# A change to a kernel

A Trainium2 kernel in raw Bass. Each change is traced through the code before it is run; then its result is given, and at the end why.

## The inputs

From the reference program:

~~~python
D_MODEL = 2048
BATCH = 1
SEQ = 256
DEPTH = 1
CHUNK = 64
N_MIXERS = 2
N_RWKV = (DEPTH + N_MIXERS - 1) // N_MIXERS
N_MAMBA = DEPTH // N_MIXERS
RWKV_HEAD = 64
RWKV_HEADS = D_MODEL // RWKV_HEAD
LORA_DECAY = 96
LORA_ICLR = 96
LORA_VALUE = 64
LORA_GATE = 256
GN_EPS = 64e-5
SSM_INNER = 2 * D_MODEL
SSM_HEAD = 64
SSM_HEADS = SSM_INNER // SSM_HEAD
SSM_GROUPS = 8
SSM_HPG = SSM_HEADS // SSM_GROUPS
SSM_STATE = 128
SSM_CONV = 4
SSM_BC = SSM_GROUPS * SSM_STATE
SSM_CONV_DIM = SSM_INNER + 2 * SSM_BC
SSM_PROJ = SSM_INNER + SSM_CONV_DIM + SSM_HEADS
FFN_HIDDEN = 5504
FFN_CONV = 3
RMS_EPS = 1e-6
N_MOD = 6
PLE_DIM = 256
ATTN_WIDTH = D_MODEL // 2
CONV_WIDTH = D_MODEL - ATTN_WIDTH
HEAD_DIM = 64
N_Q_HEADS = ATTN_WIDTH // HEAD_DIM
N_KV_HEADS = 4
GQA_GROUP = N_Q_HEADS // N_KV_HEADS
KV_WIDTH = N_KV_HEADS * HEAD_DIM
WINDOW = 128
BLOCK = 128
ROT_DIM = HEAD_DIM // 4
ROPE_THETA = 500000.0
CONV_K = 3
CONV_GROUPS = 16
EPS = 1e-6
NEG_INF = -1e30
def setup_inputs(seed=0):
    out = dict(first_inputs(seed))
    for name, value in second_inputs(seed + 1).items():
        if name != "x":
            out[name + "_2"] = value
    return out
def setup_inputs(seed=0):
    import zlib
    import numpy as np
    out = dict(_drawn_inputs(seed))
    spreads = {}
    factors = {'rwkv_w1': 4.282,
     'rwkv_w2': 4.278,
     'rwkv_a0': 3.441,
     'rwkv_ln_b': 8.0,
     'ffn_conv_b': 8.0,
     'norm_gain_2': 4.23,
     'q_norm_gain_2': 200.0,
     'k_norm_gain_2': 200.0,
     'attn_sinks_2': 64.0,
     'ple_gate_norm_gain_2': 198.5,
     'b_ple_gate_2': 200.0,
     'ple_norm_gain_2': 200.0,
     'w_ple_gate_2': 2.954}
    for name, (base, spread) in spreads.items():
        noise = np.random.default_rng([zlib.crc32(name.encode()), seed]).standard_normal(out[name].shape)
        drawn = base * np.exp(spread * noise) if base else spread * noise
        out[name] = jnp.asarray(drawn.astype(out[name].dtype))
    for name, factor in factors.items():
        out[name] = (out[name] * factor).astype(out[name].dtype)
    return out
~~~

## The kernel

This version passes the check below. Parts that the changes do not touch are left out, as marked.

~~~python
from contextlib import ExitStack
import numpy as np
import concourse.bass as bass
from concourse import mybir
F32 = mybir.dt.float32
F32R = mybir.dt.float32r
ACT = mybir.ActivationFunctionType
ALU = mybir.AluOpType
AX_X = mybir.AxisListType.X
D = 2048
S = 256
P = 128
NT = D // P
TT = S // P
CH = 64
NCH = S // CH
HD = 64
NH = D // HD
LORA = 96
FF = 5504
# ... lines 21 to 32 stand in the diff
          ("zo", NT, NT, 2 * NT, 1), ("pg", NT, NT, 2 * NT, 1)]
UNITS = {p[0]: p[1] for p in PHASES}
UNIT, TILE, STEP, HALF, PART = {}, {}, {}, {}, {}
HALF_STEPS = []
_u = _t = _s = _h = _p = 0
for _name, _nu, _nt, _ns, _split in PHASES:
    UNIT[_name], TILE[_name], STEP[_name], HALF[_name], PART[_name] = _u, _t, _s, _h, _p
# ... lines 40 to 43 left out
PARAM_COLS = [("ada_b", 96), ("ada_t", 96), ("n_mix_pre", NT), ("n_mix_post", NT), ("n_ffn_pre", NT),
# ... lines 45 to 56 left out
PCOL, NPARAM = columns(PARAM_COLS)
CCOL, NCONST = columns(CONST_COLS)
# ... lines 59 to 89 left out
class Chain:
    def __init__(self, eng, sem):
        self.eng, self.sem, self.n, self.it, self.per = eng, sem, 0, None, 0
    def add(self, ins):
        self.n += 1
        ins.then_inc(self.sem, 1)
# ... lines 96 to 100 left out
    def loop(self, n, per, first=0):
        with self.eng.Fori(first, n) as it:
            start = self.n
            self.it, self.per, self.n = it, per, start - first * per
            yield it
            assert self.n - start == per - first * per, (self.n, start, per)
        self.it, self.n = None, start + (n - first) * per
def build(nc, t, out, stage=99, dbg=None):
    with ExitStack() as ctx:
        def sb(name, shape):
            return ctx.enter_context(nc.sbuf_tensor(name, shape, F32))
        def sem(name):
            return ctx.enter_context(nc.semaphore(name))
        def param(name, i=None, n=1):
            a, b = PCOL[name]
            return prm[:, a:b] if i is None else prm[:, a + i:a + i + n]
        def param_at(name, off, i):
            return prm[:, bass.ds(PCOL[name][0] + off + i, 1)]
        def const(name):
            return cst[:, slice(*CCOL[name])]
        ring = sb("ring", [P, RING, 2048])
        prm = sb("prm", [P, NPARAM])
        cst = sb("cst", [P, NCONST])
        mod = sb("mod", [P, 96])
        omu = sb("omu", [P, 6 * NT])
        sc1 = sb("sc1", [P, NT])
        res_gate = sb("res_gate", [P, 2 * NT])
        sums = sb("sums", [P, 12])
# ... lines 129 to 134 left out
        sg = sb("sg", [P, 2, S])
# ... lines 136 to 142 left out
        mixb = place("mixb", 0, [P, NT, S])
        cum = place("cum", 16, [P, NT, S])
# ... lines 145 to 147 left out
        cb = place("cb", 112, [P, D])
        h = place("h", 120, [P, NT, S])
        mixa = place("mixa", 136, [P, NT, S])
# ... lines 151 to 171 left out
        ps = ctx.enter_context(nc.psum_tensor("ps", [P, 8, 512], F32))
        ld_c = sem("ld_c")
        ld_par = sem("ld_par")
        ld_x = sem("ld_x")
        ld_p = sem("ld_p")
        e_rdy = sem("e_rdy")
# ... lines 178 to 184 stand in the diff
        ada_used = sem("ada_used")
        mod_rdy = sem("mod_rdy")
        silu_c = sem("silu_c")
        dve_own = sem("dve_own")
        mix_a = sem("mix_a")
        mix_b = sem("mix_b")
        h_rdy = sem("h_rdy")
        xn_rdy = sem("xn_rdy")
        x0_rdy = sem("x0_rdy")
# ... lines 194 to 200 stand in the diff
        rms_rec = sem("rms_rec")
        sq_acc = sem("sq_acc")
        lora_act = sem("lora_act")
        cum_rdy = sem("cum_rdy")
# ... lines 205 to 270 left out
        part = px[:].rearrange("p n t -> p (n t)")[:, 0:4 * S].rearrange("p (b s) -> p b s", b=4)
        bk_f, ar_f = bk_t[:], ar_t[:]
        bk = bk_f.rearrange("p (i c a t) -> p i c a t", i=NT, c=NCH, a=2)
        ar = ar_f.rearrange("p (i c a t) -> p i c a t", i=NT, c=NCH, a=2)
        bkv = bk_f.rearrange("p (n a t) -> p n a t", a=2, t=CH)
        arv = ar_f.rearrange("p (n a t) -> p n a t", a=2, t=CH)
        yc = h
        xr = mixa
        esum = tmp[:, 2 * S:3 * S]
        def new_heads(k):
            return () if not 2 <= k <= 10 else (0, 1) if k == 2 else (k - 1,)
        def two_heads(k):
# ... lines 283 to 290 stand in the diff
        gs = mixb[:].rearrange("p i s -> p (i s)").rearrange("p (n t) -> p n t", t=P)
        flat_h = h[:].rearrange("p i s -> p (i s)")
        bkt = flat_h[:, 0:2048].rearrange("p (i m) -> p i m", m=P)
        tt_ = flat_h[0:CH, 2048:4096].rearrange("p (n t) -> p n t", t=CH)
        flat_c = cum[:].rearrange("p i s -> p (i s)")
        rr = flat_c[0:CH, 0:2048]
        uv = flat_c[:, 2048:4096]
        rkr = zb[:, 0:4096].rearrange("p (i s) -> p i s", s=S)
        pair = zb[:, 0:4096].rearrange("p (t s) -> p t s", s=CH)
        pair_2 = zb[:].rearrange("p (b m) -> p b m", b=2)
        st = tmp[:].rearrange("p (i v) -> p i v", v=HD)
        gab = mixb[0:CH].rearrange("p i s -> p (i s)").rearrange("p (n t) -> p n t", t=CH // 2)
        gab4 = gab.rearrange("p (c i e) t -> p c i e t", c=NCH, e=2)
        gs4 = gs.rearrange("p (i e) t -> p i e t", e=2)
        gn_rt, gn_rs, gn_bon = (tmp[0:NH, n * S:(n + 1) * S] for n in range(3))
        heads = uv[0:NH, :]
        def split64(a):
            return a.rearrange("p (c t) -> p c t", t=CH)
        def bk_tile(i, a):
            return bkv[:, bass.ds(i * NCH, NCH), a, :]
# ... lines 311 to 329 stand in the diff
            for name, nu, _, ns, split in PHASES:
                for k in range(nu):
                    released[UNIT[name] + k] = (w_lo, HALF[name] + 2 * k + 2) if split else \
                        (ada_used, ADA_REST + k + 1) if name == "ada" else (pe_step, STEP[name] + (k + 1) * ns // nu)
            def stream(name, src, n, split=True):
                b = UNIT[name]
                rounds = n // RING
                for k in range(RING):
                    if b + k >= RING:
                        sp.wait_ge(*released[b + k - RING])
                    load(b + k, src[k], 2048)
                if rounds > 1:
                    with sp.Fori(1, rounds) as it:
                        for k in range(RING):
                            if name == "ada":
                                sp.wait_ge(ada_used, it * RING + (ADA_REST + k + 1 - RING))
                            elif split:
                                sp.wait_ge(w_lo, it * (2 * RING) + (HALF[name] + 2 * (k - RING) + 2))
                            else:
                                sp.wait_ge(pe_step, it * RING + (STEP[name] + k + 1 - RING))
                            load(b + k, src[bass.ds(it * RING + k, 1)].rearrange("o p n -> (o p) n"), 2048)
                for k in range(rounds * RING, n):
                    sp.wait_ge(*released[b + k - RING])
                    load(b + k, src[k], 2048)
            def few(name, srcs):
                b = UNIT[name]
                for k, src in enumerate(srcs):
# ... lines 357 to 368 stand in the diff
            few("g2", [t["g2"][k] for k in range(2)])
            stream("wo", t["wo"], NT)
            stream("fi", t["fi"], 2 * FT)
            b = UNIT["fo"]
            for r in range(2):
                def body(it):
                    for k in range(12):
                        if r == 0:
                            sp.wait_ge(*released[b + k - RING])
                        else:
                            sp.wait_ge(w_lo, it * 24 + (HALF["fo"] + 2 * (k - RING) + 2))
                        lo = 2048 * (k % 3)
                        w = min(2048, FT * P - lo)
                        src = t["fo"][k // 3] if r == 0 else \
# ... lines 383 to 389 left out
            sp.wait_ge(pe_step, STEP["wo"])
            sp.dma_start(pt[:].rearrange("p i s -> p (i s)"), t["p"]).then_inc(ld_p, 16)
# ... lines 392 to 397 left out
            for a, b in zip(cuts, cuts[1:]):
                sp.wait_ge(x_done, 2 * NT + b)
                sp.dma_start(out[:, a * S:b * S], xr[:, a:b, :].rearrange("p i s -> p (i s)")).then_inc(st_out, 16)
            sp.wait_ge(st_out, 16 * (len(cuts) - 1))
        @block.gpsimd
        def _(pool):
# ... lines 404 to 412 stand in the diff
                with pool.Fori(1, (hi - lo) // n) as it:
# ... lines 414 to 420 stand in the diff
            for q in range(4):
                pool.wait_ge(rexp, q + 1)
                r4 = arv[:, 16 * q:16 * q + 16, 1, :]
                nc.gpsimd.tensor_tensor(r4, r4, px[:, :, 1:CH + 1], ALU.mult).then_inc(ar_rdy, 1)
            def scale_y(k, y):
                pool.wait_ge(rms_rec, k + 1)
# ... lines 427 to 429 left out
            for i in range(NT):
                pool.wait_ge(tile_free, TILE["wo"] + i + 1)
                if i:
                    pool.wait_ge(sq_acc, i)
                    nc.gpsimd.tensor_tensor(sq_sum[:], sq_sum[:], mixb[:, i, :], ALU.add).then_inc(sq_acc, 1)
                else:
                    nc.gpsimd.tensor_copy(sq_sum[:], mixb[:, 0, :]).then_inc(sq_acc, 1)
            scale_y(1, lambda q: cum[:, 4 * q:4 * q + 4, :])
            pool.wait_ge(rms_rec, 3)
            for q in (2, 3):
                nc.gpsimd.tensor_tensor(h[:, 4 * q:4 * q + 4, :], xr[:, 4 * q:4 * q + 4, :],
                                        rms_rs.unsqueeze(1).to_broadcast([P, 4, S]), ALU.mult).then_inc(xn_pool, 1)
            pool.wait_ge(x_spill, 16)
            pool.wait_ge(pe_step, STEP["fo"])
# ... lines 444 to 447 left out
            for i in range(NT):
                pool.wait_ge(tile_free, TILE["fo"] + i + 1)
# ... lines 450 to 478 left out
        def _(pe):
            mm = nc.tensor.matmul
# ... lines 481 to 492 left out
            def unit_in(u, it=None, rounds=1):
                v = 16 * (u // RING + 1)
                pe.wait_ge(landed[u % RING], v if it is None else it * (16 * rounds) + v)
            def bank_free(tile, it=None, per=BANKS):
                if tile >= BANKS:
                    pe.wait_ge(tile_free, tile + 1 - BANKS if it is None else it * per + (tile + 1 - BANKS))
            def k_tiles(w, act, bank, n=NT, m=P):
                for k in range(n):
                    last = mm(ps[0:m, bank, 0:S], w[:, k * m:(k + 1) * m], act[:, k, :],
                              start=k == 0, stop=k == n - 1)
                return last
            def project(name, act, n, first=0):
                u0, t0 = UNIT[name], TILE[name]
                def one(k, it):
                    unit_in(u0 + k, it)
                    bank_free(t0 + k, it)
                    k_tiles(ring[:, (u0 + k) % RING], act, (t0 + k) % BANKS).then_inc(pe_step, 1)
                for k in range(first, -(-first // 4) * 4):
                    one(k, None)
                with pe.Fori(-(-first // 4), n // 4) as it:
                    for k in range(4):
                        one(k, it)
# ... lines 515 to 527 left out
            def project_split(name, x2, n, between=None, x_rdy=()):
                def one(k, it):
                    bank_free(TILE[name] + k, it)
                    for x in range(2):
# ... lines 532 to 534 left out
                        split_tiles(slot, 8, x2, 8 * x, (TILE[name] + k) % BANKS, x == 0, x == 1).then_inc(pe_step, 1)
# ... lines 536 to 544 left out
            def lora_out(name, width, kt, act, per_unit):
                for k in range(NT):
# ... lines 547 to 555 left out
                    m.then_inc(pe_step, 1)
# ... lines 557 to 560 left out
            def spread_pair(val, at_col, bank, col):
                for e in range(2):
                    m = mm(ps[e * HD:(e + 1) * HD, bank, col:col + P],
                           val[:, at_col + e:at_col + e + 1].to_broadcast([P, HD]), ident, start=True, stop=True)
                return m
            def keep_clock(n, bank):
                for _ in range(n):
# ... lines 568 to 604 stand in the diff
                    pe.wait_ge(hs_used, q - 3)
# ... lines 606 to 612 stand in the diff
            for half in range(2):
                for g in range(8):
                    if g >= 4 or half:
                        if g < 4:
# ... lines 617 to 631 left out
            pe.wait_ge(mix_b, 6 * NT)
            project("v", mixb, NT)
            pe.wait_ge(ar_rdy, 5)
            pe.wait_ge(tile_free, TILE["g2"])
            pe.wait_ge(inv_rdy, 1)
            for c in range(NCH):
# ... lines 638 to 675 left out
                if c:
                    pe.wait_ge(c_r, 2 * c)
                    pe.wait_ge(e_s, c)
                    for hh in range(NH):
                        i, b = hh // 2, HD * (hh % 2)
                        m = mm(r_at(hh), ar[b:b + HD, i, c, 0, :], st[b:b + HD, i, :], start=False, stop=True,
                               skip_group_check=True)
# ... lines 683 to 745 left out
            pe.wait_ge(tile_free, TILE["wo"])
            project_split("wo", tiles_of(y_pair), NT, x_rdy=((y_lo, 2), (y_lo, 4)))
            rms(1, None, NT)
            rms(2, mixb)
            project_split("fi", tiles_of(x_pair), 2 * FT, x_rdy=((x_lo, 2), (x_lo, 4)))
# ... lines 751 to 760 left out
            x2 = tiles_of(x_pair)
# ... lines 762 to 784 left out
            def scores(n):
# ... lines 786 to 791 left out
                bank = 4 + n % 4
# ... lines 793 to 866 left out
        def _(act):
            A = nc.scalar.activation
            def at_tile(buf, i):
                return buf[:, bass.ds(i, 1), :].rearrange("p o s -> p (o s)")
            def bank(t):
                return ps[:, t % BANKS, 0:S]
# ... lines 873 to 882 left out
            def mix(name):
                m = MIX[name]
                with act.Fori(0, NT // 4) as it:
                    for k in range(4):
                        i = it * 4 + k
                        A(at_tile(MIX_BUF[name], i), at_tile(h, i), ACT.Identity,
                          scale=omu[:, bass.ds(i + m * NT, 1)]).then_inc(mix_a, 1)
# ... lines 890 to 911 left out
            def evac_split(name, n, ops, after, between=None):
                per = phase[name][1] // phase[name][2]
                def one(k, it, last=False):
# ... lines 915 to 919 left out
                    if k or it is not None:
                        ops(k - 1 if it is None else it * 4 + (k - 1), join_in(name, k - 1, it)).then_inc(tile_free, 1)
# ... lines 922 to 936 left out
                ops(n - 1, join_in(name, n - 1)).then_inc(tile_free, 1)
            def evac(name, n, ops):
                _, nu, nt, ns, split = phase[name]
                s0, t0, q, per = STEP[name], TILE[name], ns // nt, nu // nt
                def one(k, it, last=False):
                    act.wait_ge(pe_step, s0 + q * (k + 1) if it is None else it * (4 * q) + (s0 + q * (k + 1)))
                    ops(k if it is None else it * 4 + k, bank(t0 + k)).then_inc(tile_free, 1)
                rounds = n // 4 - split
                if rounds > 1:
                    with act.Fori(0, rounds) as it:
                        for k in range(4):
                            one(k, it)
                else:
                    rounds = 0
                for k in range(rounds * 4, n):
                    one(k, None, k == n - 1)
            act.wait_ge(ld_c, 16)
            A(cb[:], cb[:], ACT.Silu).then_inc(silu_c, 1)
            act.wait_ge(ld_par, 32)
# ... lines 956 to 991 stand in the diff
            act.wait_ge(hs_sum, 1)
            def r_tile(k, it=None):
                act.wait_ge(pe_step, STEP["r"] + k + 1 if it is None else it * 4 + (STEP["r"] + k + 1))
                i = k if it is None else it * 4 + k
                A(ar_tile(i, 1), split64(bank(TILE["r"] + k)), ACT.Copy).then_inc(tile_free, 1)
            for q in range(4):
# ... lines 998 to 1001 left out
                A(tmp[:], c4, ACT.Exp, scale=E05).then_inc(pw_rdy, 1)
                act.wait_ge(pw_rdy, q + 1)
                A(pend[:, 4 * q:4 * q + 4, :].rearrange("p i c -> p (i c)"), px[:, :, CH], ACT.Copy)
                for k in range(4):
                    i = 4 * q + k
                    last = A(split64(mixb[:, i, :]), bk[:, i, :, 0, :], ACT.Identity, scale=param("k_a", i), bias=oka[:, i:i + 1])
                last.then_inc(kf_rdy, 1)
                for k in range(2 * q, 2 * q + 2):
                    r_tile(k)
            for half in range(2):
                for g in range(4):
                    act.wait_ge(gab_tr, 4 * half + g + 1)
                    A(pair[:, 32 * half + 8 * g:32 * half + 8 * g + 8, :].rearrange("p t s -> p (t s)"),
                      ps[:, 4 + g, :], ACT.Copy).then_inc(pair_rdy, 1)
# ... lines 1016 to 1019 left out
            for q in range(4):
                act.wait_ge(ar_rdy, q + 1)
                A(px[:, :, 1:CH + 1], split64(flat_c[:, 1024 * q:1024 * (q + 1)]), ACT.Exp, scale=-E05).then_inc(rexp, 1)
            evac("v", NT, lambda i, b: A(at_tile(mixa, i), b, ACT.Copy))
            act.wait_ge(ar_rdy, 5)
            for c in range(NCH):
                act.wait_ge(c_v, c + 1)
                A(uv[CH:P, :], ps[0:CH, 0:4, :].rearrange("p b n -> p (b n)"), ACT.Copy).then_inc(e_v, 1)
# ... lines 1028 to 1054 left out
            act.wait_ge(tile_free, TILE["wo"])
# ... lines 1056 to 1073 left out
            def conv_pair(j, it, k0):
                for e in range(2):
# ... lines 1076 to 1086 left out
                    A(tmp[:, (k % 4) * S:(k % 4 + 1) * S], join_in("fi", k, it), ACT.Identity,
                      scale=param_at("fcw", 4 * FT, kk), bias=param_at("fcb", 0, kk)).then_inc(cv_act, 1)
# ... lines 1089 to 1120 left out
            for k in range(12):
# ... lines 1122 to 1130 left out
                if k == 11:
                    act.wait_ge(at["sum"], 1)
                    A(rt[:].rearrange("p (a n) -> p a n", a=2)[:, :, 0:20],
                      ps[:, 4, 0:64].rearrange("p (a n) -> p a n", a=2)[:, :, 0:20], ACT.Sqrt, scale=1.0 / HD,
                      bias=const("eps")[:, 0:1]).then_inc(at["root"], 1)
# ... lines 1136 to 1146 left out
            def exps(n):
                row = prob[:, n, :]
                A(row[:, 0:P], row[:, 0:P], ACT.Exp, bias=nmax[:, n:n + 1], accum_out=den[:, n:n + 1])
                A(row[:, P:3 * P], row[:, P:3 * P], ACT.Exp, bias=nmax[:, QH + n:QH + n + 1],
                      accum_out=den[:, QH + n:QH + n + 1])
# ... lines 1152 to 1208 left out
            def gate(k):
                if k >= 4:
                    act.wait_ge(x_done, 2 * NT + k - 3)
                A(tmp[:, (k % 4) * S:(k % 4 + 1) * S], join_in("pg", k), ACT.Sigmoid,
                  bias=param("b_gate", k)).then_inc(tile_free, 1)
# ... lines 1214 to 1226 left out
        def _(dve):
            V = nc.vector
            own = Chain(dve, dve_own)
            def at_tile(buf, i):
                return buf[:, bass.ds(i, 1), :].rearrange("p o s -> p (o s)")
            def ada(part):
                lo, hi, n = ADA_PARTS[part]
                for it in own.loop((hi - lo) // n, 1):
                    for j in range(n):
                        dve.wait_ge(ld_ada[part][j], it * 16 + 16)
                        w = ada_slot(part, j)
                        V.tensor_tensor_reduce(out=w, in0=w, in1=cb[:], scale=1.0, scalar=0.0, op0=ALU.mult,
                                               op1=ALU.add, accum_out=sums[:, j:j + 1]).then_inc(ada_used, 1)
                    dve.wait_ge(ada_used, it * n + (lo + n))
                    own(V.tensor_copy(mod[:, bass.ds(it * n + lo, n)], sums[:, 0:n]))
                own(V.tensor_tensor(mod[:, lo:hi], mod[:, lo:hi], prm[:, lo:hi], ALU.add))
            def mix(name, n):
                m, buf = MIX[name], MIX_BUF[name]
                with dve.Fori(0, NT // 4) as it:
                    for k in range(4):
                        i = it * 4 + k
                        dve.wait_ge(mix_a, it * 4 + (n * NT + k + 1))
                        d = at_tile(buf, i)[:, 1:S]
                        V.scalar_tensor_tensor(d, at_tile(h, i)[:, 0:S - 1], param_at("mu", m * NT, i), d,
                                               ALU.mult, ALU.add).then_inc(mix_b, 1)
# ... lines 1252 to 1287 left out
            def rec(k):
                dve.wait_ge(rms_root, k + 1)
                V.reciprocal(rms_rs, rms_rt).then_inc(rms_rec, 1)
                dve.wait_ge(rms_rec, k + 1)
            def residual(k, y, x):
                rec(k)
                done = 0 if k == 1 else 1
                for q in range(4):
                    if q < 2:
                        V.tensor_tensor(y(q), y(q), rms_rs.unsqueeze(1).to_broadcast([P, 4, S]), ALU.mult).then_inc(sprd, 1)
# ... lines 1298 to 1319 left out
            def rec_scale(k):
                dve.wait_ge(rms_root, k + 1)
                V.reciprocal(sq_sum[:], rms_rt).then_inc(rms_rec, 1)
                dve.wait_ge(rms_rec, k + 1)
            dve.wait_ge(ld_par, 32)
            own.add(V.tensor_scalar(omu[:], param("mu"), -1.0, 1.0, ALU.mult, ALU.add))
# ... lines 1326 to 1377 stand in the diff
            dve.wait_ge(hs_root, 1)
            V.reciprocal(rs[:], rt[:]).then_inc(hs_rec, 1)
            for b in range(8):
                dve.wait_ge(hs_bc, b + 1)
                d = arv[:, 8 * b:8 * b + 8, 0, :]
                V.tensor_tensor(d, d, split64(ps[:, 4 + b % 4, :]), ALU.mult).then_inc(hs_used, 1)
            dve.wait_ge(hs_used, 8)
            for q in range(4):
# ... lines 1386 to 1392 left out
                V.tensor_tensor(bkv[:, n, 0, :], bkv[:, n, 0, :], split64(tmp[:]), ALU.mult).then_inc(bk_rdy, 1)
            HC = CH // 2
            for half in range(2):
                mask = const("gmask")[0:CH, half * HC:(half + 1) * HC].unsqueeze(1).to_broadcast([CH, 16, HC])
                if half:
                    dve.wait_ge(gab_tr, 4)
                for g in range(8):
# ... lines 1400 to 1406 stand in the diff
            ta = pair_2[:, :, 0:HC * CH].rearrange("p b (t s) -> p b t s", s=CH)
            for r in range(1, HC):
                cuts = [(0, r, wide)] if r < 16 else [(0, r // 2, wide), (r // 2, r, tmp[:])]
                rooms = [room[:, 0:2 * (hi - lo) * (r - lo)].rearrange("p (b j s) -> p b j s", b=2, s=r - lo)
                         for lo, hi, room in cuts]
                for (lo, hi, _), o in zip(cuts, rooms):
# ... lines 1413 to 1428 left out
            for g in range(0, HC, 8):
                step = min(HC, 2048 // (8 * (HC - g)) // 8 * 8)
                for a in range(0, HC, step):
                    product(z, a21, t1, (a, a + step), (g, g + 8), (g, HC))
            for g in range(8, HC + 8, 8):
                step = min(HC, 2048 // (8 * g) // 8 * 8)
# ... lines 1435 to 1487 left out
                    V.tensor_tensor(yc[:, i, :], yc[:, i, :], ps[:, (TILE["g2"] + i) % BANKS, 0:S], ALU.mult).then_inc(tile_free, 1)
# ... lines 1489 to 1499 left out
                    split_x(yc, yhi, ylo, tile_free, TILE["g2"], y_lo, [(q - 3) // 2])
            y_end(7)
            split_x(yc, yhi, ylo, tile_free, TILE["g2"], y_lo, [3])
# ... lines 1503 to 1559 left out
            for k in range(12):
                if k:
                    lo_part("zk", k + 1) if k < 11 else lo_part("zg", 0)
                if k == 0:
                    first = add_part("zk", 0)
# ... lines 1565 to 1578 left out
            def masked(n):
                dve.wait_ge(at["sc"], n + 1)
                for a, b, o in ((0, P, n), (P, 3 * P, QH + n)):
                    m = V.tensor_tensor_reduce(out=prob[:, n, a:b], in0=ps[:, 4 + n % 4, a:b], in1=const("amask")[:, a:b],
                                               scale=HD ** -0.5, scalar=3 * NEG, op0=ALU.add, op1=ALU.max,
                                               accum_out=nmax[:, o:o + 1])
# ... lines 1585 to 1595 left out
            def maxima():
                sink2 = param("sink").unsqueeze(1).to_broadcast([P, 2, QH])
                two = lambda a: a.rearrange("p (a n) -> p a n", a=2)
# ... lines 1599 to 1669 left out
            for k in range(NT):
# ... lines 1671 to 1680 left out
                V.tensor_tensor(xr[:, k, :], xr[:, k, :], part[:, (TILE["zo"] + k) % 4, :], ALU.add).then_inc(tile_free, 1)
            scaled_lo(NT - 1, "n_gate", NT)
            def gate(k):
                dve.wait_ge(tile_free, TILE["pg"] + k + 1)
                g = tmp[:, (k % 4) * S:(k % 4 + 1) * S]
                V.scalar_tensor_tensor(g, ee[:, k, :], param("n_ple", k), g, ALU.mult, ALU.mult).then_inc(gate_e, 1)
# ... lines 1687 to 1689 left out
            for k in range(NT):
                if k < NT - 1:
                    lo_part("pg", k + 1)
                if k == 0:
                    first = add_part("pg", 0)
                    continue
                if k == 1:
                    rec_scale(6)
                    scale_part("pg", 0, first)
                elif k == 2:
                    gate(0)
                    gate(1)
                else:
# ... lines 1703 to 1709 stand in the diff
    def units(w):
        k, m = w.shape
        return np.ascontiguousarray(w.reshape(k // P, P, m // P, P).transpose(2, 1, 0, 3)).reshape(m // P, P, -1)
    def rows(w):
        k, m = w.shape
        return np.ascontiguousarray(w.reshape(k // P, P, m).transpose(1, 0, 2)).reshape(P, -1)
# ... lines 1716 to 1721 left out
    heads = [8 * (i // 4) + i % 4 + 4 * b for i in range(8) for b in range(2)]
# ... lines 1723 to 1726 left out
    par = {
# ... lines 1728 to 1734 left out
        "kg": np.tile(f["k_norm_gain_2"][0], 2)[:, None],
        "sink": np.tile(f["attn_sinks_2"][0][heads][None, :], (P, 1)), "cw": vec(f["conv_w_2"][0].reshape(-1)),
# ... lines 1737 to 1739 left out
    out["param"] = np.ascontiguousarray(np.concatenate([par[n] for n, _ in PARAM_COLS], axis=1))
    out["x"] = rows(f["x"][0].T)
    out["p"] = rows(f["p_2"][0, 0].T)
    out["ada"] = np.ascontiguousarray(f["ada_w"].T).reshape(96, P, D)
    out["w1"], out["a1"] = rows(f["rwkv_w1"][0]), rows(f["rwkv_a1"][0])
# ... lines 1745 to 1750 stand in the diff
    w = f["w_in_2"][0]
    q, k, v, ga, c_b, c_c, c_h, gc = (w[:, seg[n]:seg[n + 1]] for n in range(8))
    conv = np.stack([x.reshape(D, cw // P, P) for x in (c_c, c_h, c_b, gc)], axis=2).reshape(D, -1)
    out["zin"] = units(np.concatenate([k, q[:, cols], v, ga[:, cols], conv], axis=1))
    out["wp"] = halves(f["w_ple_proj_2"][0])
    out["zo"] = units(np.concatenate([f["w_out_2"][0][:aw][cols], f["w_out_2"][0][aw:]], axis=0))
# ... lines 1757 to 1768 left out
    got = r.results[0]["out_0"]
    return got.reshape(P, NT, S).transpose(2, 1, 0).reshape(1, S, D)
~~~

## The check

Each version is built for the chip and then run in the instruction-level simulator with its race detector on. The run must end, and the outputs must be finite and agree with the reference within bounds. A version can fail by a data race, a semaphore race, a deadlock, NaN or inf, wrong values, a read of memory that it has not written, or a refusal by the build. The simulator fills memory that was never written with NaN and refuses most reads of bytes that still belong to an earlier tile.

## Change 1, to the kernel above

~~~diff
--- before.py
+++ after.py
@@ -21,12 +21,13 @@
 FT = FF // P
 RING = 4
 BANKS = 4
+KO = 12
 E05 = float(np.exp(-0.5))
 RMS_EPS, GN_EPS, NEG = 1e-6, 64e-5, -1e30
 ROT, THETA, WINDOW = 16, 500000.0, 128
 QH, KVH = 16, 4
-PHASES = [("w1", 0, 1, 1, 0), ("a1", 0, 1, 1, 0), ("g1", 2, 2, 2, 0), ("w2", 0, NT, NT, 0), ("a2", 0, NT, NT, 0),
-          ("k", NT, NT, NT, 0), ("r", NT, NT, NT, 0), ("v", NT, NT, NT, 0), ("ada", 48, 0, 0, 0),
+PHASES = [("w1", 0, 1, 1, 0), ("a1", 0, 1, 1, 0), ("g1", 0, 2, 2, 0), ("k", NT - KO, NT - KO, NT - KO, 0),
+          ("w2", 1, NT, NT, 0), ("a2", 1, NT, NT, 0), ("r", NT, NT, NT, 0), ("v", NT, NT, NT, 0), ("ada", 48, 0, 0, 0),
           ("g2", 2, NT, NT, 0),
           ("wo", NT, NT, 2 * NT, 1), ("fi", 2 * FT, 2 * FT, 4 * FT, 1), ("fo", 3 * NT, NT, 6 * NT, 1),
           ("zk", 12, 12, 24, 1), ("zg", 8, 8, 16, 1), ("zc", 32, 32, 64, 1),
@@ -178,7 +179,12 @@
         e_fin = sem("e_fin")
         sprd = sem("sprd")
         gate_e = sem("gate_e")
-        ld_ada = [[sem(f"ld_ada{q}_{j}") for j in range(8 - 6 * q)] for q in range(2)]
+        ld_ada = [[sem(f"ld_ada{q}_{j}") for j in range(6 - 4 * q)] for q in range(2)]
+        ld_row = [sem(f"ld_row{j}") for j in range(RING)]
+        s1_mod = sem("s1_mod")
+        s1_step = sem("s1_step")
+        k_ev = sem("k_ev")
+        k_sq = sem("k_sq")
         landed = [sem(f"landed{j}") for j in range(RING)]
         pe_step = sem("pe_step")
         tile_free = sem("tile_free")
@@ -194,7 +200,6 @@
         gates_rdy = sem("gates_rdy")
         ld_lora = sem("ld_lora")
         ld_heads = sem("ld_heads")
-        ld_lora2 = sem("ld_lora2")
         rms_sq = [sem(f"rms_sq{k}") for k in range(7)]
         rms_sum = sem("rms_sum")
         rms_root = sem("rms_root")
@@ -283,8 +288,8 @@
             return (2 * k - 2, 2 * k - 1) if 1 <= k <= 5 else ()
         rms_rt, rms_rs = tmp[:, 0:S], tmp[:, S:2 * S]
         uw = tmp[:, 0:2 * S].rearrange("p (n s) -> p n s", n=2)
-        lora_w1, lora_a1 = ar_f[:, 0:NT * LORA], ar_f[:, 2048:2048 + NT * LORA]
-        lora_w2, lora_a2 = ar_f[0:LORA, 4096:6144], ar_f[0:LORA, 6144:8192]
+        lora_w1, lora_a1 = ar_f[:, 0:NT * LORA], ar_f[:, NT * LORA:2 * NT * LORA]
+        mix_wa = ar_f[:, 4096:4096 + 4 * S].rearrange("p (n b s) -> p n b s", n=2, b=2)
         ada4 = bk_f.rearrange("p (s n) -> p s n", s=4)
         ada2 = zb[:, 0:4096].rearrange("p (s n) -> p s n", s=2)
         pt = sg
@@ -311,19 +316,40 @@
         def ar_tile(i, a):
             return arv[:, bass.ds(i * NCH, NCH), a, :]
         MIX = {"r": 0, "k": 1, "v": 2, "w": 3, "a": 4, "g": 5}
-        MIX_BUF = {"w": mixa, "a": mixb, "g": cum, "k": mixb, "r": mixa, "v": mixb}
-        ADA_PARTS = [(0, 32, 8), (32, 48, 2)]
+        MIX_BUF = {"r": mixa, "v": mixb}
+        ADA_PARTS = [(0, 32, 6), (32, 48, 2)]
         ADA_REST = 96 - UNITS["ada"]
         def ada_slot(part, j):
-            return ada2[:, j, :] if part else ada4[:, j, :] if j < 4 else ada2[:, j - 4, :] if j < 6 else ring[:, j - 4, :]
+            return ada2[:, j, :] if part else ada4[:, j, :] if j < 4 else ada2[:, j - 4, :]
+        def mix_slot(name, i):
+            return mixb[:, i, :] if name == "k" else sg[:, i % 2, :] if name == "g" else mix_wa[:, "wa".index(name), i % 2, :]
+        def outer_bank(m):
+            return ps[:, 2 + m // 2, (m % 2) * S:(m % 2 + 1) * S]
         @block.sync
         def _(sp):
+            sp.dma_start(mixa[:].rearrange("p i s -> p (i s)"), t["x"]).then_inc(ld_x, 16)
+            sp.dma_start(cst[:], t["const"]).then_inc(ld_par, 16)
             sp.dma_start(cb[:], t["c"]).then_inc(ld_c, 16)
-            sp.dma_start(cst[:], t["const"]).then_inc(ld_par, 16)
             sp.dma_start(prm[:], t["param"]).then_inc(ld_par, 16)
-            sp.dma_start(mixa[:].rearrange("p i s -> p (i s)"), t["x"]).then_inc(ld_x, 16)
+            def ada_pair(i):
+                for j in range(2):
+                    if i >= 3:
+                        sp.wait_ge(ada_used, 2 * (i - 3) + j + 1)
+                    s = i % 3 * 2 + j
+                    sp.dma_start(ada_slot(0, s), t["ada"][i + NT * (1 - j)]).then_inc(ld_ada[0][s], 16)
+            def row(i):
+                if i >= RING:
+                    sp.wait_ge(s1_step, i - RING + 1)
+                sp.dma_start(ring[:, i % RING, 0:KO * P], t["wkr"][i]).then_inc(ld_row[i % RING], 16)
+            ada_pair(0)
             sp.dma_start(lora_w1, t["w1"]).then_inc(ld_lora, 16)
             sp.dma_start(lora_a1, t["a1"]).then_inc(ld_lora, 16)
+            for k in range(2):
+                sp.dma_start(flat_c[:, 2048 * k:2048 * (k + 1)], t["g1"][k]).then_inc(ld_lora, 16)
+            row(0)
+            for i in range(1, NT):
+                ada_pair(i)
+                row(i)
             def load(u, src, width):
                 sp.dma_start(ring[:, u % RING, 0:width], src).then_inc(landed[u % RING], 16)
             released = {}
@@ -357,12 +383,13 @@
                     if b + k >= RING:
                         sp.wait_ge(*released[b + k - RING])
                     load(b + k, src, src.shape[1])
-            few("g1", [t["g1"][k] for k in range(2)])
-            sp.wait_ge(ada_used, 16)
-            sp.dma_start(lora_w2, t["w2"]).then_inc(ld_lora2, 16)
-            sp.dma_start(lora_a2, t["a2"]).then_inc(ld_lora2, 16)
-            sp.wait_ge(ada_used, 32)
-            stream("k", t["wk"], NT, False)
+            for k in range(NT - KO):
+                sp.wait_ge(s1_step, KO + k + 1)
+                load(UNIT["k"] + k, t["wk"][k], 2048)
+            for name in ("w2", "a2"):
+                u = UNIT[name]
+                sp.wait_ge(*released[u - RING])
+                sp.dma_start(ring[0:LORA, u % RING, :], t[name]).then_inc(landed[u % RING], 16)
             stream("r", t["wr"], NT, False)
             stream("v", t["wv"], NT, False)
             stream("ada", t["ada"][ADA_REST:96], UNITS["ada"])
@@ -404,9 +431,8 @@
             def ada(part):
                 lo, hi, n = ADA_PARTS[part]
                 def load(j, it):
-                    m, step = (j // 2 + NT * (1 - j % 2), 4) if part == 0 else (lo + j, n)
-                    src = t["ada"][m] if it is None else \
-                        t["ada"][bass.ds(it * step + m, 1)].rearrange("o p n -> (o p) n")
+                    src = t["ada"][lo + j] if it is None else \
+                        t["ada"][bass.ds(it * n + lo + j, 1)].rearrange("o p n -> (o p) n")
                     pool.dma_start(ada_slot(part, j), src).then_inc(ld_ada[part][j], 16)
                 for j in range(n):
                     load(j, None)
@@ -414,7 +440,10 @@
                     for j in range(n):
                         pool.wait_ge(ada_used, it * n + (lo + j + 1 - n))
                         load(j, it)
-            ada(0)
+            pool.wait_ge(rms_rec, 1)
+            for q in range(8):
+                x2 = mixa[:, 2 * q:2 * q + 2, :]
+                nc.gpsimd.tensor_tensor(x2, x2, rms_rs.unsqueeze(1).to_broadcast([P, 2, S]), ALU.mult).then_inc(x0_rdy, 1)
             pool.wait_ge(ada_used, 32)
             ada(1)
             pool.sem_inc(ar_rdy, 1)
@@ -568,37 +597,45 @@
                     mm(ps[:, bank, 0:P], const("cen"), ident, start=True, stop=True)
             pe.wait_ge(ld_par, 32)
             rms(0, mixb)
-            pe.wait_ge(ld_lora, 32)
-            for k in range(2):
-                unit_in(UNIT["g1"] + k)
-            hidden = [(lora_w1, mixa, LORA), (lora_a1, mixb, LORA), (ring[:, UNIT["g1"]], cum, P),
-                      (ring[:, UNIT["g1"] + 1], cum, P)]
-            for k in range(NT):
-                pe.wait_ge(mix_b, 3 * (k + 1))
-                for n, (w, act, m) in enumerate(hidden):
-                    last = mm(ps[0:m, TILE["w1"] + n, 0:S], w[:, k * m:(k + 1) * m], act[:, k, :],
-                              start=k == 0, stop=k == NT - 1)
-                    if k == NT - 1:
+            pe.wait_ge(ld_lora, 64)
+            hidden = [("w", lora_w1, LORA), ("a", lora_a1, LORA), ("g", flat_c[:, 0:2048], P), ("g", flat_c[:, 2048:4096], P)]
+            for i in range(NT):
+                pe.wait_ge(mix_b, 4 * (i + 1))
+                for n, (name, w, m) in enumerate(hidden):
+                    last = mm(ps[0:m, n // 2, (n % 2) * S:(n % 2 + 1) * S], w[:, i * m:(i + 1) * m], mix_slot(name, i),
+                              start=i == 0 and n % 2 == 0, stop=i == NT - 1, skip_group_check=True)
+                    if i == NT - 1:
                         last.then_inc(pe_step, 1)
-            pe.wait_ge(ld_lora2, 32)
-            for n, (name, w) in enumerate((("w2", lora_w2), ("a2", lora_a2))):
+                pe.wait_ge(ld_row[i % RING], 16 * (i // RING + 1))
+                for m in range(KO):
+                    last = mm(outer_bank(m), ring[:, i % RING, m * P:(m + 1) * P], mixb[:, i, :],
+                              start=i == 0 and m % 2 == 0, stop=i == NT - 1, skip_group_check=True)
+                last.then_inc(s1_step, 1)
+            for k in range(NT - KO):
+                unit_in(UNIT["k"] + k)
+                if k < 2:
+                    pe.wait_ge(tile_free, 2 * k + 2)
+                else:
+                    pe.wait_ge(k_ev, 2 * k - 2)
+                k_tiles(ring[:, (UNIT["k"] + k) % RING], mixb, (TILE["k"] + k) % BANKS).then_inc(pe_step, 1)
+            for n, name in enumerate(("w2", "a2")):
                 pe.wait_ge(lora_act, n + 1)
+                unit_in(UNIT[name])
                 for k in range(NT):
                     bank_free(TILE[name] + k)
-                    mm(ps[:, (TILE[name] + k) % BANKS, 0:S], w[:, k * P:(k + 1) * P], uw[0:LORA, n, :],
-                       start=True, stop=True).then_inc(pe_step, 1)
-            pe.wait_ge(mix_b, 4 * NT)
-            project("k", mixb, NT)
-            pe.wait_ge(tile_free, TILE["r"])
+                    mm(ps[:, (TILE[name] + k) % BANKS, 0:S], ring[0:LORA, UNIT[name] % RING, k * P:(k + 1) * P],
+                       uw[0:LORA, n, :], start=True, stop=True).then_inc(pe_step, 1)
+            pe.wait_ge(k_sq, NT)
             for i in range(NT):
-                for c in range(NCH):
-                    b, o = CH * (c % 2), (c // 2) * NH + 2 * i
-                    m = mm(ps[b:b + CH, 4, o:o + 2], ar[:, i, c, 1, :], const("blk2"), start=True, stop=True)
+                for c in range(2):
+                    m = mm(ps[:, 4, c * NH + 2 * i:c * NH + 2 * i + 2], ar[:, i, 2 * c:2 * c + 2, 1, :], const("blk2"),
+                           start=True, stop=True)
             m.then_inc(hs_sum, 1)
             pe.wait_ge(mix_b, 5 * NT)
-            unit_in(UNIT["r"])
-            bank_free(TILE["r"])
-            k_tiles(ring[:, UNIT["r"] % RING], mixa, TILE["r"] % BANKS).then_inc(pe_step, 1)
+            for k in range(3):
+                unit_in(UNIT["r"] + k)
+                bank_free(TILE["r"] + k)
+                k_tiles(ring[:, (UNIT["r"] + k) % RING], mixa, (TILE["r"] + k) % BANKS).then_inc(pe_step, 1)
             pe.wait_ge(hs_rec, 1)
             for q in range(8):
                 if q >= 4:
@@ -606,7 +643,7 @@
                 for e in range(2):
                     m = head_spread(rs, 2 * q + e, 4 + q % 4, e * S)
                 m.then_inc(hs_bc, 1)
-            project("r", mixa, NT // 2, 1)
+            project("r", mixa, NT // 2, 3)
             HC = CH // 2
             pe.wait_ge(bk_rdy, 4)
             pe.wait_ge(hs_used, 8)
@@ -956,36 +993,34 @@
             act.wait_ge(ld_x, 16)
             squares(0, mixa)
             root(0)
-            with act.Fori(0, NT // 2) as it:
-                act.wait_ge(x0_rdy, it + 1)
-                for e in range(2):
-                    i = it * 2 + e
-                    A(at_tile(h, i), at_tile(mixa, i), ACT.Identity, scale=sc1[:, bass.ds(i, 1)],
-                      bias=mod[:, bass.ds(i, 1)]).then_inc(h_rdy, 1)
-                for e in range(2):
-                    i = it * 2 + e
-                    act.wait_ge(h_rdy, i + 1)
-                    for name in ("w", "a", "g"):
-                        A(at_tile(MIX_BUF[name], i), at_tile(h, i), ACT.Identity,
-                          scale=omu[:, bass.ds(i + MIX[name] * NT, 1)]).then_inc(mix_a, 1)
+            for i in range(NT):
+                act.wait_ge(x0_rdy, i // 2 + 1)
+                act.wait_ge(s1_mod, i + 1)
+                A(h[:, i, :], mixa[:, i, :], ACT.Identity, scale=sc1[:, i:i + 1], bias=mod[:, i:i + 1]).then_inc(h_rdy, 1)
+                act.wait_ge(h_rdy, i + 1)
+                if i >= 2:
+                    act.wait_ge(s1_step, i - 1)
+                for name in "wagk":
+                    A(mix_slot(name, i), h[:, i, :], ACT.Identity,
+                      scale=omu[:, MIX[name] * NT + i:MIX[name] * NT + i + 1]).then_inc(mix_a, 1)
             act.wait_ge(pe_step, STEP["w1"] + 1)
-            A(uw[0:LORA, 0, :], ps[0:LORA, TILE["w1"] % BANKS, 0:S], ACT.Tanh).then_inc(lora_act, 1)
+            A(uw[0:LORA, 0, :], ps[0:LORA, 0, 0:S], ACT.Tanh).then_inc(lora_act, 1)
             act.wait_ge(pe_step, STEP["a1"] + 1)
-            A(uw[0:LORA, 1, :], ps[0:LORA, TILE["a1"] % BANKS, 0:S], ACT.Identity).then_inc(lora_act, 1)
+            A(uw[0:LORA, 1, :], ps[0:LORA, 0, S:2 * S], ACT.Identity).then_inc(lora_act, 1)
             act.wait_ge(lora_act, 2)
             act.sem_inc(tile_free, 2)
             for k in range(2):
                 act.wait_ge(pe_step, STEP["g1"] + k + 1)
-                A(sg[:, k, :], bank(TILE["g1"] + k), ACT.Sigmoid).then_inc(tile_free, 1)
-            mix("k")
+                A(sg[:, k, :], ps[:, 1, k * S:(k + 1) * S], ACT.Sigmoid).then_inc(tile_free, 1)
+            def key_ops(i, b):
+                A(bk_tile(i, 1), split64(b), ACT.Copy)
+                return A(ar_tile(i, 0), split64(b), ACT.Identity, scale=param_at("k_k", 0, i))
+            act.wait_ge(s1_step, NT)
+            for m in range(KO):
+                key_ops(m, outer_bank(m)).then_inc(k_ev, 1)
+            evac("k", NT - KO, lambda i, b: key_ops(KO + i, b))
             evac("w2", NT, lambda i, b: A(at_tile(cum, i), b, ACT.Sigmoid, bias=param_at("w0", 0, i)))
             evac("a2", NT, lambda i, b: A(bk_tile(i, 0), split64(b), ACT.Sigmoid, bias=param_at("a0", 0, i)))
-            mix("r")
-            def key_ops(i, b):
-                A(bk_tile(i, 1), split64(b), ACT.Copy)
-                A(ar_tile(i, 0), split64(b), ACT.Identity, scale=param_at("k_k", 0, i))
-                return A(ar_tile(i, 1), split64(b), ACT.Square, scale=param_at("k_k", 0, i))
-            evac("k", NT, key_ops)
             act.wait_ge(hs_max, 1)
             A(rt[:], rt[:], ACT.Sqrt).then_inc(hs_root, 1)
             act.wait_ge(cum_rdy, NT)
@@ -1326,52 +1361,44 @@
             own.add(V.tensor_scalar(oka[:], param("k_a"), -1.0, 1.0, ALU.mult, ALU.add))
             own.add(V.memset(px[:, :, 0:1], 1.0))
             own(V.tensor_tensor(prm[:, 0:96], param("ada_b"), param("ada_t"), ALU.add))
-            def dots(it, g):
-                for j in range(4):
-                    dve.wait_ge(ld_ada[0][4 * g + j], it * 16 + 16)
-                    w = ada_slot(0, 4 * g + j)
-                    m = 4 * g + j // 2 + 2 * (j % 2)
-                    V.tensor_tensor_reduce(out=w, in0=w, in1=cb[:], scale=1.0, scalar=0.0, op0=ALU.mult,
-                                           op1=ALU.add, accum_out=sums[:, m:m + 1]).then_inc(ada_used, 1)
-            def modulation(it, g):
-                dve.wait_ge(ada_used, 4 * g + 4 if it is None else it * 8 + (4 * g + 4))
-                def two(buf, first):
-                    return buf[:, bass.ds(it * 4 + (first + 2 * g), 2)] if it is not None else buf[:, first + 2 * g:first + 2 * g + 2]
-                own.add(V.tensor_tensor(two(mod, 0), sums[:, 4 * g + 2:4 * g + 4], two(prm, 0), ALU.add))
-                own(V.tensor_tensor(two(mod, NT), sums[:, 4 * g:4 * g + 2], two(prm, NT), ALU.add))
-                own(V.scalar_tensor_tensor(two(sc1, 0), two(mod, NT), 1.0, two(prm, PCOL["n_mix_pre"][0]), ALU.add, ALU.mult))
-                x2 = mixa[:, 2 * g:2 * g + 2, :] if it is None else mixa[:, bass.ds(it * 4 + 2 * g, 2), :]
-                V.tensor_tensor(x2, x2, rms_rs.unsqueeze(1).to_broadcast([P, 2, S]), ALU.mult).then_inc(x0_rdy, 1)
-            def mixes(it, g):
-                for e in range(2):
-                    i = it * 4 + (2 * g + e)
-                    for n, name in enumerate(("w", "a", "g")):
-                        dve.wait_ge(mix_a, it * 12 + (6 * g + 3 * e + n + 1))
-                        d = at_tile(MIX_BUF[name], i)[:, 1:S]
-                        V.scalar_tensor_tensor(d, at_tile(h, i)[:, 0:S - 1], param_at("mu", MIX[name] * NT, i), d,
-                                               ALU.mult, ALU.add).then_inc(mix_b, 1)
+            def dots(i):
+                for j in range(2):
+                    s, m = i % 3 * 2 + j, i + NT * (1 - j)
+                    dve.wait_ge(ld_ada[0][s], 16 * (i // 3 + 1))
+                    w = ada_slot(0, s)
+                    V.tensor_tensor_reduce(out=w, in0=w, in1=cb[:], scale=1.0, scalar=prm[:, m:m + 1], op0=ALU.mult,
+                                           op1=ALU.add, accum_out=mod[:, m:m + 1]).then_inc(ada_used, 1)
+                dve.wait_ge(ada_used, 2 * i + 2)
+                V.scalar_tensor_tensor(sc1[:, i:i + 1], mod[:, NT + i:NT + i + 1], 1.0, param("n_mix_pre", i),
+                                       ALU.add, ALU.mult).then_inc(s1_mod, 1)
+            def mixes(i):
+                for n, name in enumerate("wagk"):
+                    dve.wait_ge(mix_a, 4 * i + n + 1)
+                    d = mix_slot(name, i)[:, 1:S]
+                    V.scalar_tensor_tensor(d, h[:, i, 0:S - 1], param("mu", MIX[name] * NT + i), d,
+                                           ALU.mult, ALU.add).then_inc(mix_b, 1)
             dve.wait_ge(silu_c, 1)
-            dots(0, 0)
-            dots(0, 1)
+            dots(0)
             rec(0)
-            dve.wait_ge(ld_x, 16)
-            for g in range(2):
-                modulation(None, g)
-            for g in range(2):
-                mixes(0, g)
-            for it in own.loop(NT // 4, 6, 1):
-                for g in range(2):
-                    dots(it, g)
-                    modulation(it, g)
-                for g in range(2):
-                    mixes(it, g)
-            mix("k", 3)
+            for i in range(1, NT):
+                dots(i)
+                mixes(i - 1)
+            mixes(NT - 1)
+            for i in range(NT):
+                own(V.tensor_scalar(mixa[:, i, :], h[:, i, :], omu[:, i:i + 1], None, ALU.mult))
+                V.scalar_tensor_tensor(mixa[:, i, 1:S], h[:, i, 0:S - 1], param("mu", i), mixa[:, i, 1:S],
+                                       ALU.mult, ALU.add).then_inc(mix_b, 1)
+            for i in range(NT):
+                if i < KO:
+                    dve.wait_ge(k_ev, i + 1)
+                else:
+                    dve.wait_ge(tile_free, TILE["k"] + i - KO + 1)
+                V.tensor_tensor(ar_tile(i, 1), ar_tile(i, 0), ar_tile(i, 0), ALU.mult).then_inc(k_sq, 1)
             with dve.Fori(0, NT // 4) as it:
                 for k in range(4):
                     dve.wait_ge(tile_free, it * 4 + (TILE["w2"] + k + 1))
                     c_i = at_tile(cum, it * 4 + k)
                     V.tensor_tensor_scan(c_i, const("smask"), c_i, 0.0, ALU.mult, ALU.add).then_inc(cum_rdy, 1)
-            mix("r", 4)
             ada(1)
             dve.wait_ge(hs_sum, 1)
             V.tensor_scalar(rt[:], ps[:, 4, 0:64], 1e-24, None, ALU.max).then_inc(hs_max, 1)
@@ -1400,7 +1427,7 @@
                     dve.wait_ge(gab_mm, 8 * half + g + 1)
                     V.tensor_tensor(gab4[:, g // 2, :, g % 2, :], ps[0:CH, 4 + g % 4, :].rearrange("p (n t) -> p n t", t=HC),
                                     mask, ALU.mult).then_inc(gab_rdy, 1)
-            mix("v", 5)
+            mix("v", 4)
             dve.wait_ge(pair_rdy, 8)
             own(V.memset(zb[:, 0:4096:CH + 1], 1.0))
             wide = ps[:, 4:8, :].rearrange("p b n -> p (b n)")
@@ -1703,7 +1730,7 @@
                     gate(k - 1)
                 join_scaled("pg", k)
             gate(NT - 1)
-_LAID = ["c", "const", "heads", "param", "x", "ada", "w1", "w2", "a1", "a2", "g1", "wk", "wr", "wv", "g2", "wo", "fi", "fo",
+_LAID = ["c", "const", "heads", "param", "x", "ada", "wkr", "w1", "w2", "a1", "a2", "g1", "wk", "wr", "wv", "g2", "wo", "fi", "fo",
          "zin", "wp", "p", "zo", "pg"]
 def lay_out(a):
     f = {k: np.asarray(v) for k, v in a.items()}
@@ -1745,6 +1772,8 @@
     out["w2"], out["a2"] = f["rwkv_w2"][0], f["rwkv_a2"][0]
     out["g1"], out["g2"] = units(f["rwkv_g1"][0]), halves(f["rwkv_g2"][0])
     out["wr"], out["wk"], out["wv"] = (units(f["rwkv_w_rkv"][0, n]) for n in range(3))
+    out["wkr"] = np.ascontiguousarray(f["rwkv_w_rkv"][0, 1][:, :KO * P]).reshape(NT, P, KO * P)
+    out["wk"] = out["wk"][KO:]
     out["wo"] = units(f["rwkv_w_o"][0])
     out["fi"] = units(fc(f["ffn_w_in"][0]))
     out["fo"] = units(f["ffn_w_out"][0])
~~~

### Trace

1. The diff, hunk by hunk.
 - Constants and `PHASES`: `KO = 12`; "g1" has no ring units, "k" has 4 units, tiles and steps and comes before "w2"/"a2", which take one unit each.
 - Semaphores: six plus two `ld_ada`, `ld_row`, `s1_mod`, `s1_step`, `k_ev`, `k_sq`; `ld_lora2` is removed.
 - Views: `lora_a1` moves to `ar_f` 1536:3072; `mix_wa` is `ar_f` 4096:5120; `mix_slot` puts g in `sg` and k in `mixb`; `outer_bank` covers banks 2 to 7.
 - Sync: loads x, ada pairs, w1/a1, g1 into `cum`, and rows of wk into `ring`; then 4 k units, w2 and a2 through the ring.
 - Pool: scales `mixa` by `rms_rs` in place of `ada(0)`.
 - PE: hidden products in banks 0 and 1, key outer products in banks 2 to 7, four remaining k tiles, w2/a2, head sums in bank 4, three early r tiles.
 - ACT: per-tile modulation and four mixes, lora activations, `key_ops`.
 - DVE: `dots`, `mixes`, the r mix into `mixa`, squares into `ar_tile(i, 1)`; v's mix index becomes 4.
 - Host: `wkr` added, `wk` cut to its last 4 units.

2. Numbering. Tiles: w1 0, a1 1, g1 2, k 4, w2 8, a2 24, r 40, v 56. r was 52, and the shift of 12 is 0 modulo `BANKS = 4`. Units: k 0, w2 4, a2 5, r 6 (formerly 18); again 0 modulo `RING`. Steps: w1 0, a1 1, g1 2, k 4, w2 8, a2 24, r 40. Later banks and slots keep their residues.

3. Rows in the ring. Row 4 waits `s1_step` 1, so row 0 has been consumed; row 15 waits 12, so row 11 has. Unit k waits `KO + k + 1`, 13 to 16, exactly row 12+k in slot k. PE waits `16 * (i // RING + 1)`: 16 for row 3, 64 for row 15. w2 waits `released[0]`, pe_step 5, and lands as landed[0] = 32. r's third unit (8, slot 0) waits w2's release, pe_step 24. All agree.

4. Ada pairs. Pair 3 reuses slots 0 and 1 after ada_used 1 and 2; pair 15 waits 25 and 26, from `dots(12)`. `dots(15)` wants `ld_ada` at 96: pairs 0, 3, ..., 15 give six loads. Row i+16 goes to `mod[:, i+16]`, row i to `mod[:, i]`, the old meaning. The starting `scalar=prm[...]` replaces the bias add; `masked` uses that operand as the starting value too. Total ada_used is 32, so Pool's `ada(1)` and DVE's waits still fit.

5. Can stage 1 wait on itself? ACT tile i needs `s1_step` i-1, from row i-2; PE row i-2 needs mix_b 4(i-1), from `mixes(i-2)`, which DVE issues after `dots(i-1)`. Pair i-1 precedes row i-1 on sync, and pair i asks only for `dots(i-3)`. Every dependence points back, so no cycle. Pool's x0_rdy needs only rms_rec 1.

6. Slot reuse. `mix_wa` and `sg` have two slots; `if i >= 2: act.wait_ge(s1_step, i - 1)` covers row i-2. `sg[:, 0]` last holds tile 14 and `sg[:, 1]` tile 15. The first sigmoid overwrites slot 0 after step 3, once row 14 is done; the second overwrites slot 1 after step 4, after both g products of row 15. SBUF is safe. `uw` overwrites `rms_rs` only after ACT has seen x0_rdy 8, so Pool has read it. `key_ops` overwrites lora weights and ada slots after `s1_step` 16, which closes those too. cum is rewritten by the w2 evacuation, after the g products.

7. Accumulation. In each shared bank the first half has `start` on its first product and the second half has none. The Trainium skill's PSUM page says `first_mm` clears bits over the bank and the quadrants written; w and a both cover 96 partitions, so a's first product overwrites and later ones add. The sums are right.

8. Who reads a half of a shared bank, and when? The outer banks are read after `act.wait_ge(s1_step, NT)`, when every outer product is over. Banks 0 and 1 differ. At i = 15 PE issues:
 - n = 0: `ps[0:96, 0, 0:256]`, pe_step 1
 - n = 1: `ps[0:96, 0, 256:512]`, pe_step 2
 - n = 2: `ps[0:128, 1, 0:256]`, pe_step 3
 - n = 3: `ps[0:128, 1, 256:512]`, pe_step 4

 ACT runs `act.wait_ge(pe_step, STEP["w1"] + 1)`, value 1, then `A(uw[0:LORA, 0, :], ps[0:LORA, 0, 0:S], ACT.Tanh)`. Does anything make it wait for n = 1? Its last previous waits are for h_rdy 16 and `s1_step` 14; neither covers row 15. PE has no wait between n = 0 and n = 1. So ACT may read bank 0, partitions 0 to 95, while PE writes the other half in the same partitions.

9. Is that a conflict although the columns differ? The PSUM page says two engines on one bank and quadrant at once collide even with disjoint columns, and asks for guards by bank. Before, `TILE["w1"] + n` gave each hidden product its own bank, so the same one-step waits were harmless. The packing moves w and a into bank 0 while the waits stay. n = 1 follows directly with 256 columns, so overlap is likely.

10. The g pair has the same shape: ACT waits pe_step 3 and reads `ps[:, 1, 0:S]` while n = 3 may write `ps[:, 1, S:2S]`. ACT first runs tanh, identity and a lora_act wait, so overlap in time is less sure, but no semaphore gives the order.

11. The rest. k tile 0 waits tile_free 2, tile 1 waits 4, tiles 2 and 3 wait k_ev 2 and 4: banks 0 to 3 have been fully read. Head sums reuse bank 4 after `k_sq` 16, which follows all of k_ev. Their two-chunk weights `ar[:, i, 2 * c:2 * c + 2, 1, :]` give 128 columns in the old partition order. mix_b reaches 64, then 80 (`5 * NT`) after r, 96 after v; mix_a goes 64 to 80, matching `mix("v", 4)`. Three r tiles use banks 0 to 2, away from the 4 to 7 spreads, and `project("r", ..., 3)` continues at tile 3.

12. Weighing. Counts, slots and data flow hold. The fault is the early read of a half-finished bank: bank 0 first, met as soon as row 15's first product completes, then bank 1. The values could still come out right if the detector looked only at bytes, which leaves some room for a pass. The forecast is a PSUM bank conflict between PE's a1 write and ACT's tanh read.

Verdict before the run: it fails with a data race (chance of passing: 24 in 100).

### Result

The version was refused by the build.

~~~text
AssertionError: matmul: the stationary operand (lhsT) lowers to [[8192, 128], [128, 2], [1, 64]], which must be a [K, M] pattern with exactly one free dimension (got 3 dims including the partition dim); slice or rearrange lhsT so its free dims merge (the compiler back end: "RHS AP can only have one free dimension")
  line 1796, in kernel: build(nc, t, out)
  line 507, in build: @block.tensor
  line 631, in _: m = mm(ps[:, 4, c * NH + 2 * i:c * NH + 2 * i + 2], ar[:, i, 2 * c:2 * c + 2, 1, :], const("blk2"),
~~~

## Trying a fix

The message refuses the stationary operand of the head sums, `ar[:, i, 2 * c:2 * c + 2, 1, :]`, which step 11 accepted. In `ar` the order is `(i c a t)` with a = 2 and t = `CH` = 64, so one chunk's squares are 64 adjacent elements and the next chunk's start 2 * 64 = 128 later. The free dims `[128, 2], [1, 64]` cannot merge, while lhsT may have one. A repair can load 64 columns per product. The per-chunk products do so with the same partitions and columns, and need no room for a contiguous copy of the squares. No other printed lhsT of the change has two free dims. Steps 8 to 10 name a separate fault that the refusal hid: reads of half-finished banks 0 and 1. ACT must wait for pe_step 2 and 4 there.

~~~diff
--- before.py
+++ after.py
@@ -628,7 +628,7 @@
             pe.wait_ge(k_sq, NT)
             for i in range(NT):
-                for c in range(2):
-                    m = mm(ps[:, 4, c * NH + 2 * i:c * NH + 2 * i + 2], ar[:, i, 2 * c:2 * c + 2, 1, :], const("blk2"),
-                           start=True, stop=True)
+                for c in range(NCH):
+                    b, o = CH * (c % 2), (c // 2) * NH + 2 * i
+                    m = mm(ps[b:b + CH, 4, o:o + 2], ar[:, i, c, 1, :], const("blk2"), start=True, stop=True)
             m.then_inc(hs_sum, 1)
             pe.wait_ge(mix_b, 5 * NT)
@@ -1004,12 +1004,11 @@
                     A(mix_slot(name, i), h[:, i, :], ACT.Identity,
                       scale=omu[:, MIX[name] * NT + i:MIX[name] * NT + i + 1]).then_inc(mix_a, 1)
-            act.wait_ge(pe_step, STEP["w1"] + 1)
+            act.wait_ge(pe_step, STEP["a1"] + 1)
             A(uw[0:LORA, 0, :], ps[0:LORA, 0, 0:S], ACT.Tanh).then_inc(lora_act, 1)
-            act.wait_ge(pe_step, STEP["a1"] + 1)
             A(uw[0:LORA, 1, :], ps[0:LORA, 0, S:2 * S], ACT.Identity).then_inc(lora_act, 1)
             act.wait_ge(lora_act, 2)
             act.sem_inc(tile_free, 2)
+            act.wait_ge(pe_step, STEP["g1"] + 2)
             for k in range(2):
-                act.wait_ge(pe_step, STEP["g1"] + k + 1)
                 A(sg[:, k, :], ps[:, 1, k * S:(k + 1) * S], ACT.Sigmoid).then_inc(tile_free, 1)
             def key_ops(i, b):
~~~

Each head sum now has one free dim of 64 elements, and four products per tile fill the same 64 columns of bank 4 on both partition halves. The later waits cannot hang, because PE reaches pe_step 4 without needing anything from ACT's lora activations. Counts stay as they were. The remaining risk is a fault that the refusal hid in the rest of a large change, such as the tensor `scalar` operand in `dots` or an overlap in a left-out layout line. Chance of passing: 73 in 100.

The patched version passed the check.

The run confirms that the build takes the 64-column operands and that the whole version passes; it was not run on a chip. The patch cures the refusal. It gives up the two-chunk products: 64 head-sum products in place of 32. A contiguous buffer for the squares, given room, would keep them. The later ACT waits give up the overlap of tanh with the last a1 product and of the first sigmoid with the last g product; no run tested them alone.

## Why change 1 failed

The deciding rule comes from the message: a matmul's stationary operand has exactly one free dimension. Before the change each head sum took one chunk, `ar[:, i, c, 1, :]`, a single run.

The second fault, of steps 8 to 10, rests on the Trainium skill's PSUM page: engines are to be kept apart by bank and quadrant, even at disjoint columns. Before the change `TILE["w1"] + n` gave each hidden product a bank of its own.

On a chip. The build refuses this version, so no program exists and nothing reaches a chip.

The trace in hindsight. Step 11 went wrong. It quoted the operand as "two-chunk weights" and closed it with "give 128 columns in the old partition order". It counted the columns and took their legality as a stationary operand for granted. Step 12's "data flow hold" left out this operand check.

Steps 8 to 10 named a second fault. The build stopped first, so that conflict was not run, and step 12's forecast and the verdict of a data race named the wrong failure. The conflict is supported by the code and by the PSUM page's rule. The patched version does not have it: ACT waits `STEP["a1"] + 1`, value 2, before both reads of bank 0, and `STEP["g1"] + 2`, value 4, before both reads of bank 1. Its pass does not show whether the detector would have reported the conflict, since no run had the old waits with a legal operand.

To carry over. When a change alters a matmul's stationary slice, for instance by taking more chunks of a rearranged view, write out its [step, count] pairs and check that the free dimensions merge into one, before looking at ordering.
